# A change to a kernel

A Trainium2 kernel in raw Bass. Each change is traced through the code before it is run; then its result is given, and at the end why.

## The inputs

From the reference program:

~~~python
D_MODEL = 1024
BATCH = 1
SEQ = 256
DEPTH = 2
CHUNK = 64
Q_BLOCK = 128
ROPE_THETA = 500000.0
HEAD_DIM = 64
MLA_HEADS = 8
DIFF_HEADS = 4
FOX_HEADS = 4
D_MIX = (MLA_HEADS + DIFF_HEADS + FOX_HEADS) * HEAD_DIM
MLA_Q_RANK = 384
MLA_KV_RANK = 256
MLA_NOPE = 64
MLA_ROPE = 32
MLA_V = HEAD_DIM
DIFF_QK = HEAD_DIM // 2
DIFF_V = HEAD_DIM
DIFF_ROT = DIFF_QK // 4
DIFF_W = DIFF_HEADS * HEAD_DIM
FOX_W = FOX_HEADS * HEAD_DIM
IN_SPLITS = (MLA_Q_RANK, MLA_KV_RANK, MLA_ROPE,
             DIFF_W, DIFF_W, DIFF_W,
             FOX_W, FOX_W, FOX_W, FOX_HEADS)
IN_COLS = MLA_Q_RANK + MLA_KV_RANK + MLA_ROPE + 3 * DIFF_W + 3 * FOX_W + FOX_HEADS
N_EXPERTS = 16
N_GROUPS = 4
GROUP_SIZE = N_EXPERTS // N_GROUPS
TOP_K = 2
D_EXPERT = 512
DEEPNORM_ALPHA = (2 * DEPTH) ** 0.25
DEEPNORM_BETA = (8 * DEPTH) ** -0.25
LN_EPS = 1e-5
RMS_EPS = 1e-6
NEG_INF = -1e30
F32 = jnp.float32
D_FF = 2816
FFN_RESIDUAL = 0.5
SSD_HEADS = 16
SSD_HEAD_DIM = 64
SSD_GROUPS = 2
WINDOW = 128
def setup_inputs(seed=0):
    out = dict(first_inputs(seed))
    for name, value in second_inputs(seed + 1).items():
        if name != "x":
            out[name + "_2"] = value
    return out
def setup_inputs(seed=0):
    import zlib
    import numpy as np
    out = dict(_drawn_inputs(seed))
    spreads = {}
    factors = {'mla_q_norm_g': 8.0,
     'mla_kv_norm_g': 3.213,
     'diff_lam_k1': 3.323,
     'diff_subln_g': 2.715,
     'mem_norm_2': 7.332,
     'mem_knorm_2': 8.0,
     'ssd_conv_b_2': 3.858,
     'attn_bqkv_2': 4.569,
     'attn_qnorm_2': 7.84,
     'attn_knorm_2': 8.0,
     'attn_sinks_2': 18.825,
     'attn_bo_2': 4.142,
     'xattn_norm_2': 8.0,
     'xattn_qnorm_2': 8.0}
    for name, (base, spread) in spreads.items():
        noise = np.random.default_rng([zlib.crc32(name.encode()), seed]).standard_normal(out[name].shape)
        drawn = base * np.exp(spread * noise) if base else spread * noise
        out[name] = jnp.asarray(drawn.astype(out[name].dtype))
    for name, factor in factors.items():
        out[name] = (out[name] * factor).astype(out[name].dtype)
    return out
~~~

## The kernel

This version passes the check below. Parts that the changes do not touch are left out, as marked.

~~~python
# ... lines 1 to 5 stand in the diff
import concourse.bass as bass
from concourse import mybir
F32 = mybir.dt.float32
F32R = mybir.dt.float32r
I32 = mybir.dt.int32
ACT = mybir.ActivationFunctionType
ALU = mybir.AluOpType
AXX = mybir.AxisListType.X
D, T, DEPTH, HD = 1024, 256, 2, 64
F, NE, FE = 2816, 16, 512
CW = 2048
NS, NR = 3, 3
# ... lines 18 to 46 left out
    hi = (np.asarray(x, np.float32).view(np.uint32) & 0xFFFFF000).view(np.float32)
# ... lines 48 to 66 left out
        at, i = 64 * (h % 2) + 32 * (h // 2 % 2), h // 4
# ... lines 68 to 78 left out
    at, out = 0, {}
# ... lines 80 to 101 left out
    at = 0
# ... lines 103 to 108 left out
    return sum(c for _, c in ROWS[stage])
# ... lines 110 to 118 left out
def pack_moving(W, wide=512):
    K, N = W.shape
    return [W[k0 * 128:(k0 + n) * 128, n0:n0 + w].reshape(n, 128, w).transpose(1, 0, 2).reshape(-1)
            for n0, w, k0, n in plan_moving(K, N, wide)]
def pack_still(W):
    return W.reshape(2, 128, 4, 128).transpose(1, 2, 0, 3).reshape(-1)
def pack_pair(G, U, f):
    g = G[:, f * 128:(f + 1) * 128].reshape(-1, 128, 128).transpose(1, 0, 2)
    u = U[:, f * 128:(f + 1) * 128].reshape(-1, 128, 128).transpose(1, 0, 2)
    return np.stack([g, u], axis=1).reshape(-1)
def pack_down(W, f):
    return W[f * 128:(f + 2) * 128].reshape(2, 128, -1).transpose(1, 0, 2).reshape(-1)
def plan_gated(nf):
    out = []
    for f in range(0, nf, 2):
        out += [("gu", f), ("gu", f + 1)]
        if f >= 2:
# ... lines 136 to 142 stand in the diff
    x = np.concatenate([G[:, f * 128:(f + 2) * 128], U[:, f * 128:(f + 2) * 128]], axis=1)
    return x[half * 512:(half + 1) * 512].reshape(4, 128, 512).transpose(1, 0, 2).reshape(-1)
def pack_experts(G, U, W):
    nf = FE // 128
    return [pack_quad(G[f // nf], U[f // nf], f % nf - f % 2, f % 2) if kind == "gu" else pack_down(W[f // nf], f % nf)
            for kind, f in plan_experts()]
def sizes_moving(K, N, wide=512):
    return [w * n for _, w, _, n in plan_moving(K, N, wide)]
WZ = 352
STREAM = []
for _l in range(DEPTH):
# ... lines 154 to 158 left out
STREAM += [("mem_wkv", sizes_moving(D, 2 * D)), ("ffn10", [CW] * len(plan_gated(F // 128))),
# ... lines 160 to 168 left out
        at, cols = 0, {}
# ... lines 170 to 242 left out
Mark = namedtuple("Mark", "sem value")
# ... lines 244 to 249 left out
class Clerk:
# ... lines 251 to 257 left out
    def tick(self, *keys, sem=None, by=1):
        sem = sem or self.name
        self.n[sem] += by
        for key in keys:
            self.K.at[key] = Mark(sem, self.n[sem])
        return self.K.sem[sem], by
# ... lines 264 to 266 left out
    def need(self, *keys):
        out = []
        for key in keys:
            if key is None or self.dry:
                continue
            if isinstance(key, list):
                out += self.need(*key)
                continue
            sem, value = key if isinstance(key, Mark) else self.K.at[key]
            if value > self.seen.get(sem, 0):
                self.seen[sem] = value
                out.append((self.K.sem[sem], value))
        return out
    def end(self, stage):
        self.K.at["end", stage, self.name] = self.last
    def chunk(self, name):
        i = self.chunks
        assert self.K.chunks[i][0] == name, (self.K.chunks[i], name)
        self.chunks += 1
        return i
# ... lines 287 to 292 left out
        after = Counter(c.n)
# ... lines 294 to 334 left out
    for _ in steps:
        pass
def mixed(main, side, places):
    at = 0
# ... lines 339 to 350 left out
def placed(plan):
    steps, places = [], []
    for x in plan:
        if x is None:
            places.append(len(steps))
        else:
            steps.append(x)
    return steps, places
def bc(ap, axis, n):
    ap = ap.unsqueeze(axis)
    shape = list(ap.shape)
    shape[axis] = n
    return ap.broadcast_to(shape)
def r3(ap, b):
    return ap.rearrange("p (a b) -> p a b", b=b)
# ... lines 366 to 379 stand in the diff
        def sb(name, n, dt=F32):
            return ctx.enter_context(nc.sbuf_tensor(name, [128, n], dt))
        self.stage = [sb(f"stage{i}", CW // 2) for i in range(2 * NS)]
        self.hi = [sb(f"hi{i}", CW, F32R) for i in range(NR)]
        self.lo = [sb(f"lo{i}", CW, F32R) for i in range(NR)]
        self.thi = sb("thi", 8 * T, F32R)
        self.tlo = sb("tlo", 8 * T, F32R)
        self.ahi = sb("ahi", 4 * T, F32R)
        self.alo = sb("alo", 4 * T, F32R)
        self.X = sb("X", 2 * D)
# ... lines 390 to 400 left out
        self.bank = [ctx.enter_context(nc.psum_tensor(f"bank{i}", [128, 512], F32)) for i in range(8)]
        names = ("pe", "act", "dve", "pool", "hi", "lo", "used", *(f"ld{i}" for i in range(2 * NS)),
                 "d_const", "d_mask", "d_x", "d_x1", "d_rw", "d_row", "d_ln", "d_late", "d_out")
        self.sem = {n: ctx.enter_context(nc.semaphore("s_" + n)) for n in names}
        self.at = {}
        self.ident = self.c("ident")
        self.zto = self.c("zto")
        self.tri, self.ones = self.zto[:, 128:256], self.zto[:, 256:384]
# ... lines 409 to 429 left out
    def row(self, stage, name):
# ... lines 431 to 434 left out
    def room(self, at, n, count=None):
        if count is None:
            return self.scr[:, at:at + n]
        return [self.scr[:, at + i * n:at + (i + 1) * n] for i in range(count)]
    def round_room(self, at, n):
        return self.scr_r[:, at:at + n]
    def load(self, s, c, i):
        name, at, n = self.chunks[i]
        for p, (x, y) in enumerate(((0, n // 2), (n // 2, n))):
# ... lines 444 to 448 left out
            s.dma_start(self.stage[b][:, :y - x], src).then_inc(*c.tick(("ld", i, p), sem=f"ld{b}", by=16))
    def split_act(self, a, c):
        i = c.splits
        c.splits += 1
        if i >= len(self.chunks):
            return
        n = self.chunks[i][2]
        for p, (x, y) in enumerate(((0, n // 2), (n // 2, n))):
            for w in c.need(("ld", i, p), ("used", i - NR) if i >= NR else None):
                a.wait_ge(*w)
            a.activation(self.hi[i % NR][:, x:y], self.stage[(2 * i + p) % (2 * NS)][:, :y - x], ACT.Copy).then_inc(
                *c.tick(("hi", i, p), sem="hi"))
    def split_dve(self, v, c):
        i = c.splits
        c.splits += 1
        if i >= len(self.chunks):
            return
        n = self.chunks[i][2]
        for p, (x, y) in enumerate(((0, n // 2), (n // 2, n))):
            for w in c.need(("ld", i, p), ("hi", i, p), ("used", i - NR) if i >= NR else None):
                v.wait_ge(*w)
            v.tensor_tensor(self.lo[i % NR][:, x:y], self.stage[(2 * i + p) % (2 * NS)][:, :y - x],
                            self.hi[i % NR][:, x:y].bitcast(F32), ALU.subtract).then_inc(
                *c.tick(("lo", i, p), sem="lo"))
# ... lines 473 to 477 left out
    def moving_pe(self, t, c, S, name, Kd, N, ready, free, src=None, turned=False, pairs=PAIRS, wide=512, quarters=None,
                  part=slice(None)):
        thi, tlo = src or (self.thi, self.tlo)
        np_ = len(pairs)
        kt = Kd // 128
        plan = plan_moving(Kd, N, wide)[part]
        turn0 = plan[0][0] // wide
        for n0, w, k0, n in plan:
# ... lines 486 to 496 left out
            def products(js, tts):
                for j in js:
                    for tt in tts:
                        xs = slice((k0 + j) * T + tt * 128, (k0 + j) * T + tt * 128 + 128)
                        ws = slice(j * w, (j + 1) * w)
# ... lines 502 to 515 left out
                m.then_inc(*c.tick(("used", i), *([(S, name, "mm", turn, 1)] if full else []), sem="used"))
            elif early:
# ... lines 518 to 521 left out
                m.then_inc(*c.tick(("used", i), *([(S, name, "mm", turn, tt) for tt in range(2)] if full else []),
                                   sem="used"))
            elif full:
                products(range(n), [0]).then_inc(*c.tick((S, name, "mm", turn, 0)))
                products(range(n), [1]).then_inc(*c.tick(("used", i), (S, name, "mm", turn, 1), sem="used"))
            else:
                products(range(n), range(2)).then_inc(*c.tick(("used", i), sem="used"))
            yield
    def pair_pe(self, t, c, S, name, f, bank, ready, free, turned=False):
        i = c.chunk(name)
        hi, lo = self.hi[i % NR], self.lo[i % NR]
        for x in c.need(("hi", i, 1), ("lo", i, 1), free, None if turned else ready):
            t.wait_ge(*x)
        def part(s, ks):
            out = self.bank[bank][:, s * T:(s + 1) * T]
            for k in ks:
                ws = slice((s * 8 + k) * 128, (s * 8 + k + 1) * 128)
# ... lines 539 to 550 left out
        part(1, range(8)).then_inc(*c.tick(("used", i), (S, "prod", f), sem="used"))
    def quad_pe(self, t, c, S, name, f, ready, free):
        i = c.chunk(name)
        hi, lo = self.hi[i % NR], self.lo[i % NR]
        for x in c.need(("hi", i, 1), ("lo", i, 1), free if f % 2 == 0 else None, ready):
            t.wait_ge(*x)
        for j in range(2):
            for s in range(2):
                out = self.bank[4 + (f - f % 2 + j) % 4][:, s * T:(s + 1) * T]
                for kk in range(4):
                    k = 4 * (f % 2) + kk
                    ws = slice(kk * 512 + (2 * s + j) * 128, kk * 512 + (2 * s + j + 1) * 128)
# ... lines 563 to 566 left out
        m.then_inc(*c.tick(("used", i), *([(S, "prod", f - 1), (S, "prod", f)] if f % 2 else []), sem="used"))
    def turn_pe(self, t, c, S, tag, src, kts, ready, free, b0=4, strip=None):
# ... lines 569 to 579 left out
    def turn_act(self, a, c, S, tag, kts, scale=None, free=None, hi=None, b0=4):
        hi = self.thi if hi is None else hi
# ... lines 582 to 593 left out
    def turn_dve(self, v, c, S, tag, kts, scale=None, free=None, hi=None, lo=None, b0=4, part=slice(None)):
        hi = self.thi if hi is None else hi
        lo = self.tlo if lo is None else lo
# ... lines 597 to 612 left out
    def turned(S, tag, kts=8):
        return [(S, tag, "lo", n) for n in range((kts + 1) // 2)]
# ... lines 615 to 629 left out
        for tt in range(2):
# ... lines 631 to 633 left out
            g.tensor_tensor(st[:, 15:16], st[:, 14:15], self.c("half")[:, :1], ALU.pow).then_inc(*c.tick((S, "rstd", tt)))
    def ln_scaled(self, v, c, S, src):
        for tt in range(2):
# ... lines 637 to 649 left out
        for tt in range(2):
# ... lines 651 to 674 left out
        for tt in range(2):
            self.rms_act(a, c, S, ("n", tt), src[tt], 1, D, ready[tt], 64 + 8 * tt, junk)
    def rms_x_dve(self, v, c, S, src, out):
        for tt in range(2):
# ... lines 679 to 684 left out
        for tt in range(2):
# ... lines 686 to 701 left out
    def heads_act(self, a, c, S, tag, n, width, dst, banks, p0=0, free=None):
# ... lines 703 to 710 left out
    def heads_dve(self, v, c, S, tag, n, width, dst, banks, p0=0, free=None):
# ... lines 712 to 729 left out
    def strips_act(self, a, c, S, tag, dst, bank, free=None):
# ... lines 731 to 733 left out
    def strips_dve(self, v, c, S, tag, dst, bank, free=None):
        for w in c.need((S, tag, "tp"), free):
            v.wait_ge(*w)
        v.tensor_copy(dst[:, 0:2 * T], self.bank[bank][:, :]).then_inc(*c.tick((S, tag, "ev")))
# ... lines 738 to 747 left out
    def attention_pe(self, t, c, S, units, ready, free, sc, pt, lean=False, order=None):
# ... lines 749 to 792 left out
    def attention_dve(self, v, c, S, units, pt, st2=None, lean=False, order=None):
        for u, p in order or self.parts(len(units)):
            unit = units[u]
            H, nk = len(unit["heads"]), unit["nk"]
            per, nt, dv, scale = unit.get("per", 512 // nk), nk // 128, unit["dv"], unit["scale"]
            c0 = 96 + 80 * (u % 2)
            m, s, x, b = (self.st[:, c0 + 16 * i:c0 + 16 * i + H] for i in range(4))
            if p == 1:
# ... lines 801 to 808 left out
                if "shift" in unit:
                    v.scalar_tensor_tensor(m, m, scale, unit["shift"], ALU.mult, ALU.add).then_inc(*c.tick())
                    for w in c.need(c.last):
                        v.wait_ge(*w)
                    v.tensor_tensor(b, unit["shift"], m, ALU.subtract).then_inc(*c.tick((S, "bias", u)))
                elif "sink" in unit:
                    v.scalar_tensor_tensor(r3(m, H // 2), r3(m, H // 2), scale, unit["sink"], ALU.mult, ALU.max).then_inc(
# ... lines 816 to 818 left out
                    v.tensor_tensor(r3(x, H // 2), unit["sink"], r3(m, H // 2), ALU.subtract).then_inc(*c.tick())
                    v.tensor_scalar(b, m, -1.0, None, ALU.mult).then_inc(*c.tick((S, "bias", u)))
                else:
                    v.tensor_scalar(b, m, -scale, None, ALU.mult).then_inc(*c.tick((S, "bias", u)))
# ... lines 823 to 839 left out
            elif p == 4:
                hp = 512 // dv
                for i in range((H + hp - 1) // hp):
# ... lines 843 to 847 left out
                    if "lam" in unit:
# ... lines 849 to 852 left out
                        v.tensor_tensor(r3(unit["out"], dv), o8[:, 0:hb:2, :], o8[:, 1:hb:2, :], ALU.subtract).then_inc(
# ... lines 854 to 861 left out
    def attention_act(self, a, c, S, units, sc, pt, order=None):
        for u, p in order or self.parts(len(units)):
            unit = units[u]
            H, nk, scale = len(unit["heads"]), unit["nk"], unit["scale"]
# ... lines 866 to 877 left out
            elif p == 3:
                for w in c.need((S, "pT", u, 0), (S, "o", u - 2) if u > 1 else None):
                    a.wait_ge(*w)
                a.activation(pt[u % 2][:, 0:512], self.bank[4][:, :], ACT.Copy).then_inc(*c.tick((S, "pt", u, 0)))
            yield
    def gated_pe(self, t, c, S, name, plan, ready, turned, free4, free0, aside=None, quad=False):
        nf = max(f for k, f in plan if k == "gu") + 1
        for kind, f in plan:
            if kind == "gu" and quad:
                self.quad_pe(t, c, S, name, f, ready if f == 0 else None,
                             [(S, "out", f - 4), (S, "out", f - 3)] if f >= 4 else [free4[f, 4 + f], free4[f + 1, 5 + f]]
                             if f % 2 == 0 else None)
                continue
            if kind == "gu":
                self.pair_pe(t, c, S, name, f, 4 + f % 4, ready if f == 0 else None,
                             (S, "out", f - 4) if f >= 4 and (f, 4 + f % 4) not in free4 else free4[f, 4 + f % 4],
                             turned and f == 0)
                if aside:
                    aside(f)
                continue
            i = c.chunk(name)
            hi, lo = self.hi[i % NR], self.lo[i % NR]
            for w in c.need(("hi", i, 1), ("lo", i, 1), [(S, "alo", f + j) for j in range(2)],
                            free0 if f == 0 else None):
                t.wait_ge(*w)
            last = f + 2 == nf
            for tt in range(2):
                for j, half in [(j, h) for h in range(2) for j in range(2)] if last else [(j, h) for j in range(2) for h in range(2)]:
                    at = ((f + j) % 4) * T + tt * 128
                    xs = slice(at, at + 128)
                    ws = slice(j * D + half * 512, j * D + half * 512 + 512)
                    out = self.bank[tt * 2 + half][:, :]
                    t.matmul(out, self.ahi[:, xs], hi[:, ws], start=(f + j == 0), stop=False)
                    t.matmul(out, self.ahi[:, xs], lo[:, ws], start=False, stop=False)
                    m = t.matmul(out, self.alo[:, xs], hi[:, ws], start=False, stop=(f + j == nf - 1))
                    if last and j == 1 and (tt, half) != (1, 1):
# ... lines 914 to 934 stand in the diff
                                (S, "alo", f - 4) if f >= 4 else None):
                    a.wait_ge(*w)
                a.activation(self.ahi[:, sl], val[f % 4], ACT.Copy).then_inc(*c.tick((S, "ahi", f)))
            if aside:
                aside(f)
    def gated_pool(self, g, c, S, plan, at, gate, aside=None):
        sil = self.room(at, T, 4)
        for kind, f in plan:
            if kind == "gu":
                for w in c.need((S, "sil", f)):
                    g.wait_ge(*w)
# ... lines 946 to 981 stand in the diff
            self.split_dve(v, c)
        if not full:
            return
        for tt in range(2):
            x = self.x(tt)[:, n0:n0 + w]
            for y in c.need((S, name, "mm", turn, tt), c.last):
                v.wait_ge(*y)
            v.tensor_tensor(x, x, self.bank[PAIRS[turn % 2][tt]][:, :w], ALU.add).then_inc(
                *c.tick((S, name, "ev", turn, tt), (S, "x", tt), (S, "y", tt, turn)))
            if bias is not None:
# ... lines 992 to 994 left out
    def add_act(self, a, c, name):
        for _ in self.pieces(c, name, D, D):
            self.split_act(a, c)
# ... lines 998 to 1001 left out
        for tt in range(2):
# ... lines 1003 to 1013 left out
    def rstd(self, tt):
        return self.st[:, 65 + 8 * tt:66 + 8 * tt]
# ... lines 1016 to 1018 left out
    def rms_turn_dve(self, v, c, S, before, gain, at):
        xn = self.room(at, D, 2)
        for tt in range(2):
# ... lines 1022 to 1024 left out
            v.tensor_scalar(xn[tt], self.x(tt), self.rstd(tt), None, ALU.mult).then_inc(*c.tick((S, "xn", tt)))
# ... lines 1026 to 1029 left out
    def turn_rows_pe(self, t, c, S, tag, src, ready, free):
        for tt in range(2):
            for n in range(4):
# ... lines 1033 to 1037 left out
                m.then_inc(*c.tick((S, tag, "tp", n)))
    def raw_turn_pe(self, t, c, S, before, free):
        for n in range(4):
# ... lines 1041 to 1046 left out
            m.then_inc(*c.tick((S, "n", "tp", n)))
    def raw_turn_act(self, a, c, S, before, gain, junk):
        self.turn_act(a, c, S, "n", 8, scale=gain)
        self.half_squares_act(a, c, S, before, junk)
    def raw_turn_dve(self, v, c, S, gain):
        self.turn_dve(v, c, S, "n", 8, scale=gain)
        for tt in range(2):
            self.half_means_dve(v, c, S, tt)
    def begin_act(self, a, c):
        for _ in range(NR - 1):
# ... lines 1057 to 1059 left out
        xs = self.mixer_rooms()["y"]
        for tt in range(2):
# ... lines 1062 to 1076 left out
        at = q_at + 4096
        proj = self.room(0, IN_COLS, 2)
        R = {"proj": proj, "q": self.room(q_at, 768, 2),
             "v": self.room(q_at + 3072, 512, 2), "att": self.room(at, 1024, 4),
             "qT": self.room(at + 4096, 8 * T), "kT": self.room(at + 6144, 8 * T),
             "fqT": self.room(at + 8192, 2 * T), "fkT": self.room(at + 9216, 2 * T), "y": self.room(at + 8192, D, 2)}
# ... lines 1083 to 1092 left out
    def mixer_units(self, l, S):
        R = self.mixer_rooms()
# ... lines 1095 to 1097 left out
        def unit(tt, heads, out, m, kT_, qT_, place, **kw):
# ... lines 1099 to 1130 left out
            kind = {"banked": paired} if "lam" in kw else {"banked": forgetting} if "shift" in kw else {"scores": scores}
# ... lines 1132 to 1136 left out
        for tt, hs in ((0, range(8)), (1, range(4)), (1, range(4, 8))):
            units.append(unit(tt, list(hs), R["o_diff"], 128, kT, qT,
                              lambda h: (32 * (h // 2), 32 * (h // 2) + 32, h % 2 * T), scale=32 ** -0.5, lam=self.lam[:, 2:3],
                              ready=[(S, "dq", "ev"), (S, "dk", "ev")],
                              v=vals(lambda k: col(k, "dv"), hs[0] // 2, 2)))
        for tt in (0, 1):
            units.append(unit(tt, list(range(4)), R["o_fox"], 384, fkT, fqT,
                              lambda h: (64 * (h // 2), 64 * (h // 2) + 64, h % 2 * T), per=2, scale=0.125, shift=cum[tt],
                              ready=[(S, "fq", "ev"), (S, "fk", "ev"), (S, "cum"), (S, "lb")],
                              v=vals(lambda k: col(k, "fv"), 0)))
        for tt, hs in ((0, range(8)), (1, range(4)), (1, range(4, 8))):
            units.append(unit(tt, list(hs), R["o_mla"], 128, kT, qT, lambda h: (0, 96, h * T), scale=96 ** -0.5,
                              ready=[self.heads(S, "hq", 8), *[(S, "hk", "ev", n) for n in range(6)]],
# ... lines 1150 to 1158 left out
        for tt in range(2):
            self.rms_act(a, c, S, ("dn", tt), o[tt], 4, 64, (S, "o", 2), 80 + 8 * tt, self.gb_[:, 1088:1152])
    def diff_means_dve(self, v, c, S):
        for tt in range(2):
            self.rms_dve(v, c, S, ("dn", tt), 4, 64, 1e-6, 80 + 8 * tt)
    def diff_pow(self, g, c, S):
        for tt in range(2):
# ... lines 1166 to 1168 left out
        for tt in range(2):
# ... lines 1170 to 1179 left out
        hi, lo = self.hi[i % NR], self.lo[i % NR]
# ... lines 1181 to 1194 left out
        S, (before, ln, src) = f"mix{l}", self.before_mixer(l)
        R = self.mixer_rooms()
# ... lines 1197 to 1199 left out
        ev = lambda name, turn: [(S, name, "ev", turn, tt) for tt in range(2)]
# ... lines 1201 to 1204 left out
        for i, _ in enumerate(self.moving_pe(t, c, S, wi_a, D, 1024, x, [(None, None)] * 2, turned=True)):
# ... lines 1206 to 1259 left out
        for tt in range(2):
# ... lines 1261 to 1267 left out
        for tt in range(2):
# ... lines 1269 to 1272 left out
        S, (before, ln, src) = f"mix{l}", self.before_mixer(l)
        R = self.mixer_rooms()
# ... lines 1275 to 1306 left out
        for i, _ in enumerate(proj_in(wi_a, 1024, 0)):
# ... lines 1308 to 1384 left out
        for _ in self.pieces(c, wo_a, 512, D):
            self.split_act(a, c)
        y = R["y"]
        for half in range(2):
# ... lines 1389 to 1413 left out
        for tt in range(2):
# ... lines 1415 to 1445 left out
        S, (before, ln, src) = f"mix{l}", self.before_mixer(l)
        R = self.mixer_rooms()
        proj, q, vv, qT, kT, y = (R[n] for n in ("proj", "q", "v", "qT", "kT", "y"))
        col = lambda tt, i: self.col(proj, tt, i)
        row = lambda n: self.row("mla", n)
# ... lines 1451 to 1486 left out
        for i, _ in enumerate(proj_in(wi_a, 1024, 0)):
# ... lines 1488 to 1579 left out
            v.tensor_copy(vv[1], self.bank[7][:, :]).then_inc(*c.tick((S, ukv, "ev", 0, 1)))
# ... lines 1581 to 1601 left out
        for turn, n0, w, full in self.pieces(c, wo_a, 512, D):
# ... lines 1603 to 1621 left out
        S = f"mix{l}"
        R = self.mixer_rooms()
        for i, at in ((0, 64), (1, 72)):
# ... lines 1625 to 1642 left out
        S, R = f"moe{l}", self.moe_rooms(l)
# ... lines 1644 to 1650 left out
        S, R = f"moe{l}", self.moe_rooms(l)
# ... lines 1652 to 1657 left out
        S, R = f"moe{l}", self.moe_rooms(l)
# ... lines 1659 to 1664 left out
        S, M = f"moe{l}", f"mix{l}"
# ... lines 1666 to 1677 left out
        S, R = f"moe{l}", self.moe_rooms(l)
# ... lines 1679 to 1686 left out
        S, R, M = f"moe{l}", self.moe_rooms(l), f"mix{l}"
# ... lines 1688 to 1696 left out
        R = {"es": self.room(0, 2048), "xT": self.room(2048, 8 * T), "mm": self.room(4096, D, 2)}
# ... lines 1698 to 1716 left out
        last = l == DEPTH - 1
# ... lines 1718 to 1721 left out
        S, R = f"moe{l}", self.moe_rooms(l)
# ... lines 1723 to 1735 left out
        S, R = f"moe{l}", self.moe_rooms(l)
# ... lines 1737 to 1740 left out
        for tt in range(2):
# ... lines 1742 to 1766 left out
        S, R = f"moe{l}", self.moe_rooms(l)
# ... lines 1768 to 1792 left out
        S, R = f"moe{l}", self.moe_rooms(l)
# ... lines 1794 to 1809 left out
        for tt in range(2):
# ... lines 1811 to 1833 left out
        for tt in range(2):
# ... lines 1835 to 1873 left out
        for tt in range(2):
# ... lines 1875 to 1879 left out
        for turn, n0, w, full in self.pieces(c, "mem_wkv", D, 2 * D, part=slice(2, None)):
# ... lines 1881 to 1893 left out
        S, R = f"moe{l}", self.moe_rooms(l)
# ... lines 1895 to 1905 left out
        S, R = f"moe{l}", self.moe_rooms(l)
# ... lines 1907 to 1936 left out
        S, R = f"moe{l}", self.moe_rooms(l)
# ... lines 1938 to 1940 left out
        for tt in range(2):
# ... lines 1942 to 1958 left out
        S, R = f"moe{l}", self.moe_rooms(l)
# ... lines 1960 to 1965 left out
        S, R = f"moe{l}", self.moe_rooms(l)
# ... lines 1967 to 2000 left out
    def compact_pe(self, t, c, l):
# ... lines 2002 to 2004 left out
        def turn(p):
            for w in c.need((V, "val", p), (V, "alo", p - 2) if p > 1 else (V, "back", p)):
                t.wait_ge(*w)
            for j in range(2):
                m = t.transpose(self.bank[6 + p % 2][:, j * C:(j + 1) * C], R["val"][p % 2][:, j * C:(j + 1) * C], self.ident)
            m.then_inc(*c.tick((V, "tp", p)))
# ... lines 2011 to 2028 left out
        for kind, f in plan_experts():
# ... lines 2030 to 2032 left out
            if kind == "d":
# ... lines 2034 to 2041 left out
                for j in range(2):
                    xs = slice((p % 4) * T + j * C, (p % 4) * T + (j + 1) * C)
                    for half in range(2):
                        ws = slice(j * D + half * 512, j * D + half * 512 + 512)
# ... lines 2046 to 2055 left out
            for kk in range(4):
# ... lines 2057 to 2059 left out
                xs, ws = slice(k * 512 + g * C, k * 512 + (g + 1) * C), slice(kk * 512, (kk + 1) * 512)
# ... lines 2061 to 2097 left out
    def mem_first_act(self, a, c, V, R):
        self.turn_act(a, c, V, "mm", 8, scale="mem_norm")
        for turn, n0, w, full in self.pieces(c, "mem_wkv", D, 2 * D, part=slice(0, 2)):
            self.split_act(a, c)
            for tt in range(2) if full else ():
                for x in c.need((V, "mem_wkv", "mm", 0, tt)):
                    a.wait_ge(*x)
                a.activation(R["mk"][tt][:, 0:w], self.bank[tt][:, :w], ACT.Copy).then_inc(*c.tick((V, "mem_wkv", "ev", 0, tt)))
    def compact_act(self, a, c, l):
        S, R = f"moe{l}", self.moe_rooms(l)
        V, C, nf = (S, "compact"), 128, FE // 128 * 4
        def turn(p):
            for w in c.need((V, "tp", p), (V, "down", p - 4) if p > 3 else None, (V, "alo", p - 4) if p > 3 else None):
                a.wait_ge(*w)
            a.activation(self.ahi[:, (p % 4) * T:(p % 4 + 1) * T], self.bank[6 + p % 2][:, 0:T],
                         ACT.Copy).then_inc(*c.tick((V, "ahi", p)))
        def collect(g):
            for half in range(2):
# ... lines 2116 to 2118 left out
                a.activation(R["sent"][g][0][:, half * 512:half * 512 + 512], self.bank[2 * (g % 2) + half][:, :],
                             ACT.Copy).then_inc(*c.tick((V, "yhi", g, half)))
        for k in range(8):
            for w in c.need((V, "fetch", k)):
                a.wait_ge(*w)
            a.activation(R["ghi"][:, k * 512:(k + 1) * 512], self.bank[k][:, :], ACT.Copy).then_inc(*c.tick((V, "xhi", k)))
        for kind, f in plan_experts():
# ... lines 2126 to 2133 left out
            if f % 2:
                for w in c.need((V, "prod", p), (V, "val", p - 2) if p > 1 else None):
                    a.wait_ge(*w)
                a.activation(R["sil"][p % 2], self.bank[4 + p % 2][:, 0:T], ACT.Silu).then_inc(*c.tick((V, "sil", p)))
# ... lines 2138 to 2145 left out
    def compact_dve(self, v, c, l):
        S, R = f"moe{l}", self.moe_rooms(l)
        V, C, nf = (S, "compact"), 128, FE // 128 * 4
        def turn(p):
            for w in c.need((V, "ahi", p)):
                v.wait_ge(*w)
            sl = slice((p % 4) * T, (p % 4 + 1) * T)
            v.tensor_tensor(self.alo[:, sl], self.bank[6 + p % 2][:, 0:T], self.ahi[:, sl].bitcast(F32),
                            ALU.subtract).then_inc(*c.tick((V, "alo", p)))
        def collect(g):
            for half in range(2):
                sl = slice(half * 512, half * 512 + 512)
                for w in c.need((V, "yhi", g, half)):
                    v.wait_ge(*w)
                v.tensor_tensor(R["sent"][g][1][:, sl], self.bank[2 * (g % 2) + half][:, :], R["sent"][g][0][:, sl].bitcast(F32),
                                ALU.subtract).then_inc(*c.tick((V, "ylo", g, half)))
        def send(g, tt):
            for half in range(2):
                bk = self.bank[2 * (g % 2) + half]
                sl = slice(half * 512, half * 512 + 512)
# ... lines 2166 to 2170 left out
                else:
                    v.tensor_tensor(R["y"][tt][:, sl], R["y"][tt][:, sl], bk[:, :], ALU.add).then_inc(
                        *c.tick((V, "sent", g, tt, half)))
        for k in range(8):
            sl = slice(k * 512, (k + 1) * 512)
            for w in c.need((V, "xhi", k)):
                v.wait_ge(*w)
            v.tensor_tensor(R["glo"][:, sl], self.bank[k][:, :], R["ghi"][:, sl].bitcast(F32), ALU.subtract).then_inc(
# ... lines 2179 to 2182 left out
        for kind, f in plan_experts():
# ... lines 2184 to 2195 left out
            if f % 2:
                for w in c.need((V, "sil", p), (V, "tp", p - 2) if p > 1 else (V, "gc")):
                    v.wait_ge(*w)
                v.scalar_tensor_tensor(R["val"][p % 2], R["sil"][p % 2], R["gc"][:, f // 4:f // 4 + 1],
                                       self.bank[4 + p % 2][:, T:2 * T], ALU.mult, ALU.mult).then_inc(*c.tick((V, "val", p)))
# ... lines 2201 to 2215 left out
        for tt in range(2):
            if l == DEPTH - 1:
                self.turn_dve(v, c, V, "mm", 8, scale="mem_norm", part=slice(3 * tt, 3 * tt + 3 - 2 * tt))
# ... lines 2219 to 2223 left out
            self.ln_scaled(v, c, V, R["y"])
            return
        pieces = self.pieces(c, "mem_wkv", D, 2 * D, part=slice(0, 2))
        next(pieces)
        self.split_dve(v, c)
        self.ln_scaled(v, c, V, R["y"])
        next(pieces)
        self.split_dve(v, c)
    FFN = {"ffn10": ("ffn1_norm0", "moe1"), "ffn20": ("ffn2_norm0", "cross0"),
           "ffn11": ("ffn1_norm1", "ffn20"), "ffn21": ("ffn2_norm1", "cross1")}
    def freed(self, S):
# ... lines 2235 to 2241 stand in the diff
        w = {"cross0": "xwo0", "cross1": "xwo1", "ssd": "out_ssd"}[S]
        return [(S, w, "ev", b // 2, b % 2) for b in range(4)] + self.turned(S, "o")
    def ffn_pe(self, t, c, S):
        gain, before = self.FFN[S]
        free = self.freed(before)
        plan = plan_gated(F // 128)
# ... lines 2248 to 2293 stand in the diff
        plan = plan_gated(F // 128)
# ... lines 2295 to 2318 stand in the diff
                for w in c.need((S, "sum", tt, half)):
                    v.wait_ge(*w)
                v.scalar_tensor_tensor(x, self.bank[tt * 2 + half][:, :], 0.5, x, ALU.mult, ALU.add).then_inc(
                    *c.tick((S, "y", tt, half), (S, "x", tt)))
        c.end(S)
    def ffn_pool(self, g, c, S):
        if S == "ffn10":
            for tt in range(2):
                self.rms_pool(g, c, S, ("mk", tt), 4, 96 + 32 * tt)
        else:
            self.rms_x_pool(g, c, S)
        c.end(S)
    def head_scaled(self, v, c, S, tag, x, H, w, gain, col, rows, *done):
# ... lines 2332 to 2337 left out
        v.tensor_tensor(r3(x, w), r3(x, w), bc(gain, 1, H), ALU.mult).then_inc(*c.tick(*done))
# ... lines 2339 to 2345 left out
    def cross_pe(self, t, c, l):
        S, before, wq, wo = f"cross{l}", ("ssd", "swa")[l], f"xwq{l}", f"xwo{l}"
# ... lines 2348 to 2376 left out
        for tt in range(2):
            for h in range(4):
# ... lines 2379 to 2385 left out
                m.then_inc(*c.tick((S, "o", "tp", h)))
        for _ in self.moving_pe(t, c, S, wo, D, D, self.turned(S, "o"), [[(S, "exp", 0)] * 2, [(S, "exp", 1)] * 2],
                                turned=True):
            pass
        c.end(S)
    def cross_act(self, a, c, l):
        S, before, wq, wo = f"cross{l}", ("ssd", "swa")[l], f"xwq{l}", f"xwo{l}"
        q, qT, P, pt = self.cross_rooms()
        junk = self.room(2 * D, D)
# ... lines 2395 to 2399 left out
        def heads(n):
            for w in c.need((S, ("h", n), "tp", 0)):
                a.wait_ge(*w)
            for i in range(2):
                a.activation(qT[:, (4 * n + i) * T:(4 * n + i + 1) * T], self.bank[4 + 2 * n][:, i * T:(i + 1) * T], ACT.Copy,
                             scale=self.vec(f"xqn{l}", i)).then_inc(*c.tick((S, ("h", n), "ev", 0)))
        for i, (turn, n0, w, full) in enumerate(self.pieces(c, wq, D, D)):
            self.split_act(a, c)
            if full:
                for tt in range(2):
                    for x in c.need((S, wq, "mm", turn, tt), (S, ("n", tt), "r")):
                        a.wait_ge(*x)
                    a.activation(q[tt][:, n0:n0 + w], self.bank[PAIRS[turn % 2][tt]][:, :w], ACT.Copy,
                                 scale=self.rstd(tt)).then_inc(
# ... lines 2414 to 2429 left out
        for tt in range(2):
            for w in c.need((S, "pT", tt, 0)):
                a.wait_ge(*w)
            a.activation(pt[tt][:, 0:512], self.bank[4 + 2 * tt][:, :], ACT.Copy).then_inc(*c.tick((S, "pt", tt, 0)))
# ... lines 2434 to 2436 left out
    def cross_dve(self, v, c, l):
        S, before, wq, wo = f"cross{l}", ("ssd", "swa")[l], f"xwq{l}", f"xwo{l}"
# ... lines 2439 to 3291 left out
def program(nc, d, out):
    with ExitStack() as ctx:
        K = Kernel(nc, ctx, d)
# ... lines 3295 to 3328 left out
~~~

## The check

Each version is built for the chip and then run in the instruction-level simulator with its race detector on. The run must end, and the outputs must be finite and agree with the reference within bounds. A version can fail by a data race, a semaphore race, a deadlock, NaN or inf, wrong values, a read of memory that it has not written, or a refusal by the build. The simulator fills memory that was never written with NaN and refuses most reads of bytes that still belong to an earlier tile.

## Change 1, to the kernel above

~~~diff
--- before.py
+++ after.py
@@ -1,5 +1,4 @@
 from collections import Counter, namedtuple
-from dataclasses import dataclass
 from contextlib import ExitStack
 import math
 import numpy as np
@@ -136,7 +135,8 @@
             out.append(("d", f - 2))
     return out + [("d", nf - 2)]
 def pack_gated(G, U, W):
-    return [pack_pair(G, U, f) if kind == "gu" else pack_down(W, f) for kind, f in plan_gated(G.shape[1] // 128)]
+    return [pack_quad(G, U, f - f % 2, f % 2) if kind == "gu" else pack_down(W, f)
+            for kind, f in plan_gated(G.shape[1] // 128)]
 def plan_experts():
     return plan_gated(NE * FE // 128)
 def pack_quad(G, U, f, half):
@@ -366,14 +366,6 @@
 def even_odd(ap, w):
     return ap.rearrange("p (s b d) -> p b s d", b=2, d=w)
 PAIRS = [(0, 1), (2, 3)]
-@dataclass
-class Factor:
-    row: object
-    diag: list
-    junk: object
-    strips: list
-    def out(self, f):
-        return self.strips[f % 4]
 class Kernel:
     def __init__(self, nc, ctx, d):
         self.nc, self.d = nc, d
@@ -914,21 +906,21 @@
                         m.then_inc(*c.tick((S, "sum", tt, half)))
             m.then_inc(*c.tick(("used", i), (S, "down", f), (S, "sum", 1, 1), sem="used"))
     @staticmethod
-    def strips_then(f, quad, factor):
+    def strips_then(f, quad):
         if quad:
             return [f - 1, f] if f % 2 else []
-        return {0: [], 1: [], 2: [0, 1], 3: [2, 3]}.get(f, [f]) if factor else [f]
-    def gated_act(self, a, c, S, name, plan, at, gate=False, aside=None, quad=False, factor=None):
+        return [f]
+    def gated_act(self, a, c, S, name, plan, at, gate=False, aside=None, quad=False):
         sil, val = self.room(at, T, 4), self.room(at + 4 * T, T, 4)
         for kind, f in plan:
             c.chunk(name)
             self.split_act(a, c)
             if kind == "d":
                 continue
-            for f in self.strips_then(f, quad, factor):
-                gate_in = factor.out(f)[:, :T] if factor else self.bank[4 + f % 4][:, :T]
+            for f in self.strips_then(f, quad):
+                gate_in = self.bank[4 + f % 4][:, :T]
                 sl = slice((f % 4) * T, (f % 4 + 1) * T)
-                for w in c.need((S, "out", f) if factor else (S, "prod", f), (S, "val", f - 4) if f >= 4 else None):
+                for w in c.need((S, "prod", f), (S, "val", f - 4) if f >= 4 else None):
                     a.wait_ge(*w)
                 a.activation(sil[f % 4], gate_in, ACT.Silu).then_inc(*c.tick((S, "sil", f)))
                 for w in c.need((S, "val", f), (S, "down", f - 4 - f % 2) if f >= 4 else None,
@@ -946,36 +938,139 @@
                 g.tensor_tensor(sil[f % 4], sil[f % 4], gate(f), ALU.mult).then_inc(*c.tick((S, "gate", f)))
                 if aside:
                     aside(f)
-    def gated_dve(self, v, c, S, name, plan, at, gate=False, aside=None, quad=False, factor=None):
+    def gated_dve(self, v, c, S, name, plan, at, gate=False, aside=None, quad=False):
         sil, val = self.room(at, T, 4), self.room(at + 4 * T, T, 4)
         for kind, f in plan:
             c.chunk(name)
             self.split_dve(v, c)
             if kind == "d":
                 continue
-            for f in self.strips_then(f, quad, factor):
+            for f in self.strips_then(f, quad):
                 up = self.bank[4 + f % 4][:, T:]
                 sl = slice((f % 4) * T, (f % 4 + 1) * T)
-                if factor:
-                    if f == 0:
-                        for w in c.need((S, "across")):
-                            v.wait_ge(*w)
-                        v.tensor_copy(factor.row, self.bank[0][:, :T]).then_inc(*c.tick((S, "row")))
-                    for w in c.need((S, "prod", f), (S, "row"), (S, "sil", f - 4) if f >= 4 else None):
-                        v.wait_ge(*w)
-                    v.tensor_tensor(r3(factor.out(f), T), r3(self.bank[4 + f % 4][:, :], T), bc(factor.row, 1, 2),
-                                    ALU.mult).then_inc(*c.tick((S, "out", f)))
-                    up = factor.out(f)[:, T:]
                 for w in c.need((S, "gate" if gate else "sil", f), (S, "ahi", f - 4) if f >= 4 else None):
                     v.wait_ge(*w)
                 v.tensor_tensor(val[f % 4], sil[f % 4], up, ALU.mult).then_inc(
-                    *c.tick((S, "val", f), *(() if factor else ((S, "out", f),))))
+                    *c.tick((S, "val", f), (S, "out", f)))
                 for w in c.need((S, "ahi", f), (S, "down", f - 4 - f % 2) if f >= 4 else None, c.last):
                     v.wait_ge(*w)
                 v.tensor_tensor(self.alo[:, sl], val[f % 4], self.ahi[:, sl].bitcast(F32), ALU.subtract).then_inc(
                     *c.tick((S, "alo", f)))
             if aside:
                 aside(f)
+    def wide_rooms(self, at):
+        return self.room(at, T, 2), [self.room(at + (2 + 2 * q) * T, T, 2) for q in range(2)]
+    def wide_pe(self, t, c, S, plan, at, ready, free, held, aside=None):
+        _, val = self.wide_rooms(at)
+        last = max(f for k, f in plan if k == "gu") // 2
+        def turn(p):
+            bank = 4 + 2 * (p % 2)
+            for w in c.need((S, "val", p, 0), (S, "val", p, 1), held(p, 6)):
+                t.wait_ge(*w)
+            for j in range(2):
+                for tt in range(2):
+                    m = t.transpose(self.bank[bank][:, j * T + tt * 128:j * T + tt * 128 + 128],
+                                    val[p % 2][tt][:, j * 128:(j + 1) * 128], self.ident)
+            m.then_inc(*c.tick((S, "tp", p)))
+        for kind, f in plan:
+            p = f // 2
+            i = c.chunk(S)
+            hi, lo = self.hi[i % NR], self.lo[i % NR]
+            for w in c.need(("hi", i, 1), ("lo", i, 1)):
+                t.wait_ge(*w)
+            if kind == "gu":
+                if f % 2 == 0:
+                    for w in c.need([(S, "alo", p - 2), (S, "val", p - 2, 1)] if p > 1 else None, held(p, 4)):
+                        t.wait_ge(*w)
+                for kk in range(4):
+                    k = 4 * (f % 2) + kk
+                    ws = slice(kk * 512, (kk + 1) * 512)
+                    for w in c.need(ready[k // 2]):
+                        t.wait_ge(*w)
+                    for tt in range(2):
+                        xs = slice(k * T + tt * 128, k * T + tt * 128 + 128)
+                        out = self.bank[4 + 2 * (p % 2) + tt][:, :]
+                        t.matmul(out, self.thi[:, xs], hi[:, ws], start=(k == 0), stop=False)
+                        t.matmul(out, self.thi[:, xs], lo[:, ws], start=False, stop=False)
+                        m = t.matmul(out, self.tlo[:, xs], hi[:, ws], start=False, stop=(k == 7))
+                        if k == 7 and tt == 0:
+                            m.then_inc(*c.tick((S, "prod", p, 0)))
+                m.then_inc(*c.tick(("used", i), *([(S, "prod", p, 1)] if f % 2 else []), sem="used"))
+                if f % 2 == 0 and p:
+                    turn(p - 1)
+                continue
+            for w in c.need((S, "alo", p), free if p == 0 else None):
+                t.wait_ge(*w)
+            for tt in range(2):
+                for j, half in [(j, h) for h in range(2) for j in range(2)] if p == last else \
+                        [(j, h) for j in range(2) for h in range(2)]:
+                    xs = slice(((f + j) % 4) * T + tt * 128, ((f + j) % 4) * T + tt * 128 + 128)
+                    ws = slice(j * D + half * 512, j * D + half * 512 + 512)
+                    out = self.bank[tt * 2 + half][:, :]
+                    t.matmul(out, self.ahi[:, xs], hi[:, ws], start=(f + j == 0), stop=False)
+                    t.matmul(out, self.ahi[:, xs], lo[:, ws], start=False, stop=False)
+                    m = t.matmul(out, self.alo[:, xs], hi[:, ws], start=False, stop=(p == last and j == 1))
+                    if p == last and j == 1 and (tt, half) != (1, 1):
+                        m.then_inc(*c.tick((S, "sum", tt, half)))
+                if p == last - 1 and tt == 0:
+                    turn(last)
+            m.then_inc(*c.tick(("used", i), (S, "down", p), (S, "sum", 1, 1), sem="used"))
+            if aside:
+                aside(p)
+    def wide_act(self, a, c, S, plan, at, scaled=True, aside=None):
+        sil, _ = self.wide_rooms(at)
+        last = max(f for k, f in plan if k == "gu") // 2
+        def turn(p):
+            sl = slice((p % 2) * 512, (p % 2) * 512 + 512)
+            for w in c.need((S, "tp", p), [(S, "down", p - 2), (S, "alo", p - 2)] if p > 1 else None):
+                a.wait_ge(*w)
+            a.activation(self.ahi[:, sl], self.bank[4 + 2 * (p % 2)][:, :], ACT.Copy).then_inc(*c.tick((S, "ahi", p)))
+        for kind, f in plan:
+            p = f // 2
+            c.chunk(S)
+            self.split_act(a, c)
+            if kind == "gu" and f % 2:
+                for tt in range(2):
+                    for w in c.need((S, "prod", p, tt), (S, "val", p - 1, tt) if p else None,
+                                    (S, ("n", tt), "r") if scaled else None):
+                        a.wait_ge(*w)
+                    a.activation(sil[tt], self.bank[4 + 2 * (p % 2) + tt][:, 0:T], ACT.Silu,
+                                 scale=self.rstd(tt) if scaled else 1.0).then_inc(*c.tick((S, "sil", p, tt)))
+            elif kind == "gu" and p:
+                turn(p - 1)
+            elif kind == "d" and p == last - 1:
+                turn(last)
+            if aside:
+                aside(kind, f)
+    def wide_dve(self, v, c, S, plan, at, scaled=True, aside=None):
+        sil, val = self.wide_rooms(at)
+        last = max(f for k, f in plan if k == "gu") // 2
+        def turn(p):
+            sl = slice((p % 2) * 512, (p % 2) * 512 + 512)
+            for w in c.need((S, "ahi", p), (S, "down", p - 2) if p > 1 else None):
+                v.wait_ge(*w)
+            v.tensor_tensor(self.alo[:, sl], self.bank[4 + 2 * (p % 2)][:, :], self.ahi[:, sl].bitcast(F32),
+                            ALU.subtract).then_inc(*c.tick((S, "alo", p)))
+        for kind, f in plan:
+            p = f // 2
+            c.chunk(S)
+            self.split_dve(v, c)
+            if kind == "gu" and f % 2:
+                for tt in range(2):
+                    up = self.bank[4 + 2 * (p % 2) + tt][:, T:]
+                    for w in c.need((S, "sil", p, tt), (S, "tp", p - 2) if p > 1 else None):
+                        v.wait_ge(*w)
+                    if scaled:
+                        v.scalar_tensor_tensor(val[p % 2][tt], up, self.rstd(tt), sil[tt], ALU.mult, ALU.mult).then_inc(
+                            *c.tick((S, "val", p, tt)))
+                    else:
+                        v.tensor_tensor(val[p % 2][tt], sil[tt], up, ALU.mult).then_inc(*c.tick((S, "val", p, tt)))
+            elif kind == "gu" and p:
+                turn(p - 1)
+            elif kind == "d" and p == last - 1:
+                turn(last)
+            if aside:
+                aside(kind, f)
     def add_dve(self, v, c, S, name, pair_turn, bias=None, split=True):
         turn, n0, w, full = pair_turn
         if split:
@@ -2235,7 +2330,7 @@
         if S == "moe1":
             return [(S, "mem_wkv", "ev", 2 + b // 2, b % 2) for b in range(4)] + [joined(S)] * 4
         if S.startswith("ffn"):
-            return [(S, "y", b // 2, b % 2) for b in range(4)] + [(S, "val", f) for f in (20, 21, 18, 19)]
+            return [(S, "y", b // 2, b % 2) for b in range(4)] + [(S, "alo", 10), (S, "val", 10, 1), (S, "alo", 9), (S, "val", 9, 1)]
         if S == "swa":
             return [(S, "wo_2", "ev", b // 2, b % 2) for b in range(4)] + [(S, "pt", 5, 0), (S, "pt", 5, 1)] + \
                 self.turned(S, "o2", 4)
@@ -2248,46 +2343,33 @@
         if S == "ffn10":
             R = self.moe_rooms(1)
             self.turn_pe(t, c, S, "n", lambda tt: R["xn"][tt], 8, self.normed(S), free[4:])
-            def aside(f):
-                if f == 3:
+            def aside(p):
+                if p == 0:
                     self.heads_pe(t, c, S, "mk", lambda tt, i: R["mk"][tt][:, i * 128:(i + 1) * 128], 8, 128,
-                                  (S, "mkn"), (4, 5, 6, 7), [(S, "val", f) for f in range(4)])
-            free4 = {(4 + m, 4 + m): (S, "mk", "ev", m) for m in range(4)}
+                                  (S, "mkn"), (4, 5, 6, 7), [(S, "alo", 0), (S, "val", 0, 1), (S, "val", 1, 0), (S, "val", 1, 1)])
+            mk = {(2, 4): [(S, "mk", "ev", 0), (S, "mk", "ev", 1)], (1, 6): (S, "mk", "ev", 2), (3, 4): (S, "mk", "ev", 3)}
+            self.wide_pe(t, c, S, plan, R["ffn"], self.turned(S, "n"), free[0:4], lambda p, b: mk.get((p, b)), aside)
         else:
-            R = self.factor()
             self.raw_turn_pe(t, c, S, before, free[4:])
-            def aside(f):
-                if f == 1:
-                    for tt in range(2):
-                        for w in c.need((S, "diag", tt), free[0]):
-                            t.wait_ge(*w)
-                        m = t.matmul(self.bank[0][:, tt * 128:(tt + 1) * 128], self.ones, R.diag[tt], start=True, stop=True)
-                    m.then_inc(*c.tick((S, "across")))
-            free4 = {}
-        free4.update({(f, 4 + f): (S, "n", "lo", f) for f in range(4)})
-        self.gated_pe(t, c, S, S, plan, self.turned(S, "n"), True, free4,
-                     free[0:4] + [None if S == "ffn10" else (S, "row")], aside)
+            self.wide_pe(t, c, S, plan, 3 * D, self.turned(S, "n"), free[0:4], lambda p, b: None)
         c.end(S)
-    def factor(self):
-        return Factor(self.room(0, T), self.room(T, 128, 2), self.room(2 * T, 512), self.room(1024, 2 * T, 4))
     def ffn_act(self, a, c, S):
         gain, before = self.FFN[S]
         plan = plan_gated(F // 128)
         if S == "ffn10":
             R = self.moe_rooms(1)
             self.turn_act(a, c, S, "n", 8, scale=gain)
-            def aside(f):
-                if f == 0:
+            def aside(kind, f):
+                if (kind, f) == ("gu", 0):
                     for tt in range(2):
                         self.rms_act(a, c, S, ("mk", tt), R["mk"][tt], 4, 256,
                                      [("moe1", "mem_wkv", "ev", n, tt) for n in range(2)], 96 + 32 * tt, self.memk[:, 0:D])
-                if f == 3:
+                if (kind, f) == ("d", 0):
                     self.heads_act(a, c, S, "mk", 8, 128, self.memk, (4, 5, 6, 7))
-            self.gated_act(a, c, S, S, plan, R["ffn"], aside=aside)
+            self.wide_act(a, c, S, plan, R["ffn"], False, aside)
         else:
-            R = self.factor()
-            self.raw_turn_act(a, c, S, before, gain, R.junk)
-            self.gated_act(a, c, S, S, plan, 3 * D, factor=R)
+            self.raw_turn_act(a, c, S, before, gain, self.room(2 * T, 512))
+            self.wide_act(a, c, S, plan, 3 * D)
         c.end(S)
     def ffn_dve(self, v, c, S):
         gain, before = self.FFN[S]
@@ -2295,24 +2377,19 @@
         if S == "ffn10":
             R = self.moe_rooms(1)
             self.turn_dve(v, c, S, "n", 8, scale=gain)
-            def aside(f):
-                if f == 0:
+            def aside(kind, f):
+                if (kind, f) == ("gu", 0):
                     for tt in range(2):
                         self.rms_dve(v, c, S, ("mk", tt), 4, 256, 1e-6, 96 + 32 * tt)
                     for tt in range(2):
                         self.head_scaled(v, c, S, ("mk", tt), R["mk"][tt], 4, 256, self.row("mem", "kn"), 96 + 32 * tt,
                                          "row_mem", (S, "mkn"))
-                if f == 3:
+                if (kind, f) == ("d", 0):
                     self.heads_dve(v, c, S, "mk", 8, 128, self.memk, (4, 5, 6, 7))
-            self.gated_dve(v, c, S, S, plan, R["ffn"], aside=aside)
+            self.wide_dve(v, c, S, plan, R["ffn"], False, aside)
         else:
-            R = self.factor()
             self.raw_turn_dve(v, c, S, gain)
-            for tt in range(2):
-                for w in c.need((S, ("n", tt), "r")):
-                    v.wait_ge(*w)
-                v.tensor_scalar(R.diag[tt], self.ident, self.rstd(tt), None, ALU.mult).then_inc(*c.tick((S, "diag", tt)))
-            self.gated_dve(v, c, S, S, plan, 3 * D, factor=R)
+            self.wide_dve(v, c, S, plan, 3 * D)
         for tt in range(2):
             for half in range(2):
                 x = self.x(tt)[:, half * 512:half * 512 + 512]
~~~

### Trace

1. Diff, in order.
 - The `dataclass` import and `Factor` go.
 - `pack_gated` packs "gu" chunks with `pack_quad` instead of `pack_pair`.
 - `strips_then`, `gated_act` and `gated_dve` lose the factor path.
 - `wide_rooms`, `wide_pe`, `wide_act` and `wide_dve` are new. They use banks 4 to 7 for products with tokens on the partitions, then transposes back into bank 4 or 6, ahi/alo slots of 512 columns, and banks 0 to 3 for the down sums.
 - `freed` for ffn names the new keys.
 - `ffn_pe`, `ffn_act` and `ffn_dve` call the wide functions. The `free4` dictionary and the "diag", "across" and "row" steps disappear.

2. Chunk shapes. `pack_pair` gave 2*8*128 = 2048 words per partition; `pack_quad` gives 4*512 = 2048. STREAM still lists `[CW] * len(plan)`, so sizes agree. One row block kk holds gate columns 0:256 and up columns 256:512. `ws = slice(kk*512, (kk+1)*512)` therefore yields gate in bank columns :T and up in T:, with T = 256. Half f%2 carries k = 4*(f%2)+kk. The layout is consistent.

3. Plan by hand. nf = 22, so the order is gu0 gu1 gu2 gu3 d0 gu4 gu5 d2 … gu20 gu21 d18 d20, and `last` = 10. PE runs turn(p-1) after each even gu with p > 0, and turn(10) in the middle of d18. ACT and DVE run turn(p-1) at the even gu and turn(10) at d18. At the end, gu20 gives turn(9), gu21 gives sil and val 10, and d18 needs alo 9, then turn(10), then d20 needs alo 10. No cycle appears.

4. Steady-state bank reuse. Pair p writes banks 4+2*(p%2) and the next one. For p = 2 the earlier readers are alo 0 (bank 4) and val 0,1 (bank 5). `[(S, "alo", p - 2), (S, "val", p - 2, 1)]` covers both. turn(p) overwrites bank 4 or 6 after `(S, "val", p, 0)`, whose DVE instruction waited for sil p,0, so the gate and up reads are over.

5. Rooms. sil[tt] at p waits for val p-1,tt; val[p%2] waits for tp p-2. The ahi slot (p%2)*512 waits for down p-2 and alo p-2. The down product reads ((2p+j)%4)*T, which is (p%2)*512 + j*T and matches. The rooms span 6T words, against 8T before.

6. Could rstd be read before it exists? ACT waits for `(S, ("n", tt), "r")`. DVE reads rstd after `(S, "sil", p, tt)`, which follows that ACT wait. With the wait carried through sil, removing "diag" and "row" leaves no gap. Silu(rstd*g) times rstd*u is the right algebra for a per-token factor, because tokens now lie on partitions.

7. The mk heads in ffn10. PE runs `heads_pe` after d0 with waits alo 0, val 0,1, val 1,0 and val 1,1, one per bank 4 to 7. After it, gu4 is held by mk ev 0 and 1 through `(2, 4)`; turn(1) into bank 6 is held by ev 2 through `(1, 6)`; gu6 into bank 7 is held by ev 3 through `(3, 4)`, with bank 6 covered by alo 1. Here each bank has its release.

8. Now p = 0, where banks 4 to 7 were just used by the turn of x. Which bank belongs to which `(S, "n", "lo", n)`? The removed line states it: `free4.update({(f, 4 + f): (S, "n", "lo", f) for f in range(4)})`; bank 4+f is free once lo f has finished reading it. `raw_turn_pe` and `turn_pe` receive `free[4:]`, one entry per bank 4 to 7, in agreement. The bodies of `turn_act` and `turn_dve` are left out.

9. First trip of `wide_pe`: f = 0, p = 0.
 - Waits are ("hi", i, 1) and ("lo", i, 1) for the chunk.
 - `... if p > 1 else None` gives none, and `held(0, 4)` gives none: the lambda returns None in three stages, and `mk.get((0, 4))` returns None in ffn10.
 - At k = 0, `c.need(ready[0])` waits for lo 0 alone.
 - tt = 0 then writes bank 4 with three matmuls, which lo 0 releases. tt = 1 writes `self.bank[5][:, :]` with start=True. `ready[1]`, which is lo 1, is first awaited at k = 2, after k = 0 and k = 1 have both written bank 5.

10. Could some other wait cover lo 1? The chunk's own split might, if DVE did it after the turn. On ACT `begin_act` splits NR-1 = 2 chunks ahead, and `wide_dve` calls `split_dve` once per chunk after `raw_turn_dve` or `turn_dve`; the stage's first chunk was likely split on DVE too in the preceding stage, ahead of the turn. Its marks say nothing about lo 1. The waits inside the turn on PE concern earlier stages (`free[4:]`). The gated path awaited lo 1 before writing bank 5, and here that wait comes too late.

11. Could order on one engine help? PE's transposes precede its matmuls, but the readers of bank 5 are ACT ("hi" 1) and DVE ("lo" 1). The DVE queue begins lo 1 only after lo 0, and a semaphore at lo 0's value shows nothing about lo 1. In time, three 512-column matmuls on bank 4 stand against what is in all about one 512-column read of PSUM on DVE, so a real overlap is likely as well. The Trainium skill's PSUM page says that a TensorE write and a VectorE read of one bank and quadrant at once are a PSUM_COLLISION, and that semaphores must guard by bank.

12. Bank 6 and 7 at p = 1: by gu2 the k loop of p = 0 has passed ready[0] to ready[3], so lo 2 and lo 3 are done. Only bank 5 is exposed.

13. `freed`: alo 10, val 10,1, alo 9 and val 9,1 name the last readers of banks 4 (p = 10), 5, 6 (p = 9) and 7. Keys are ticked under those names. Consumers of old ffn keys in the lines left out cannot be seen.

14. Weighing. Layout, reuse, rooms and order of steps hold. The unordered write is bank 5 at k = 0, tt = 1, in every ffn stage, against the read by lo 1 (and possibly hi 1). No printed wait orders it, on any schedule. The forecast is a data race on a PSUM bank, met at the first ffn stage; the residual doubt is the body of the turn that is left out.

Verdict before the run: it fails with a data race (chance of passing: 21 in 100).

### Result

The version failed with a data race.

~~~text
PsumBankConflict: PSUM bank conflict (core 0): PE WRITE(bank5) and the earlier Activation READ(bank5) both use PSUM bank 5, partitions 0-31, and nothing orders them: the earlier instruction is Activation instruction #869 and engine PE is only synchronized with Activation instructions through #867.
Prior Instruction I-33002 : ACT Activation out=[dt.float32r@thi_set+768:[[2048, 128], [1, 256]]] in=[dt.float32@bank5_set+256:[[512, 128], [1, 256]], 0, dt.float32@vecs_sb_set+11:[[216, 128], [1, 1]], 0] func=ActivationFunctionType.Copy  update:S[s_act]++1
Current Instruction I-16050 :  PE Matmult out=[dt.float32@bank5_set:[[512, 128], [1, 512]]] in=[dt.float32r@hi0_set:[[2048, 128], [1, 512]], dt.float32r@thi_set+128:[[2048, 128], [1, 128]]] start_tensor_calc=True stop_tensor_calc=False tile_size=(128, 128) tile_position=(0, 0) 
~~~

## Trying a fix

Steps 9 to 11 found this fault: PE I-16050 is the k = 0, tt = 1 write of bank5, and Activation #869 (I-33002) still reads it, while PE knows Activation only through #867. A repair must await `ready[1]` before that write.

~~~diff
--- before.py
+++ after.py
@@ -986,5 +986,5 @@
                     k = 4 * (f % 2) + kk
                     ws = slice(kk * 512, (kk + 1) * 512)
-                    for w in c.need(ready[k // 2]):
+                    for w in c.need(ready[k // 2], ready[1]):
                         t.wait_ge(*w)
                     for tt in range(2):
~~~

At k = 0 PE now waits for lo 0 and lo 1 before its first write, and lo 1 follows hi 1 on bank 5. Banks 6 and 7 are first written after lo 2 and lo 3. The turn's transposes are issued before this wait, so it likely adds no deadlock. Left-out users of old ffn keys or of the room at `3 * D` could still hide a fault, but the printed reuse waits hold, so a pass is expected. Chance of passing: 87 in 100.

The patched version passed the check.

The run confirms that awaiting lo 1 before bank 5's first product cures the fault; it was not run on a chip. The wait is wider than needed: tt = 0 at k = 0 touches only bank 4, so awaiting `ready[1]` just before tt = 1 would let those three matmuls overlap the last reads of bank 5. "must await" is too strong: a bank already released would serve too. "still reads it" overstates "nothing orders them". That lo 1 follows hi 1 rests on left-out lines.

## Why change 1 failed

The rule that decides the case is the message's, and the Trainium skill's PSUM page agrees: two engines' accesses to one bank and quadrant must be ordered by a semaphore, whatever operand the wait is named for. Before the change, a chunk of `pair_pe` wrote one bank alone, and lo 1 had been awaited before the chunk that wrote bank 5. On a chip an overlap raises PSUM_COLLISION and can corrupt the read; whether the two would overlap there was not run.

The trace in hindsight. The forecast was right, and step 9 decided it. Step 11 named both readers; the message reports the ACT one, and the DVE read was equally unordered. Step 7 leaned on the left-out `heads_act` and `heads_dve`, step 8 and the "one 512-column read" of step 11 on the left-out turn bodies, and step 10 on the left-out parts of `begin_act`; for bank 5 the result bears out steps 8 and 10. The width of the DVE read stays unseen; the ACT read in the message is 256 columns wide. The trace named no second fault, and the run of the patched version showed none. The patched version keeps the layout, bank use, transposes and `freed` keys, which supports steps 2 to 7, 12 and 13 in the simulator only.

To carry over. When a product is re-tiled so that one chunk writes several PSUM banks from its first contraction step, check for each bank that its previous readers are ordered before that bank's first write, by a wait for their marks or by another wait that implies them; a wait placed per operand slice may come too late for the output bank.
